# A change to a kernel

A Trainium2 kernel in Tile for eight cores. Each change is traced through the code before it is run; then its result is given, and at the end why.

## The inputs

From the reference program:

~~~python
D_MODEL = 2048
BATCH = 1
SEQ = 256
DEPTH = 2
GRID_W = 64
N_MIXERS = 2
HEAD_DIM = 128
A_HEADS = 16
A_KV_HEADS = 4
ROPE_THETA = 10000.0
A_Q_BLOCK = 128
A_QKV_WIDTH = (A_HEADS + 2 * A_KV_HEADS) * HEAD_DIM
B_GROUPS = ((128, 1), (512, 4), (2048, 16))
B_HEADS_PER_GROUP = 8
B_Q_BLOCK = 64
B_WIDTH = len(B_GROUPS) * B_HEADS_PER_GROUP * HEAD_DIM
B_QKV_WIDTH = 3 * B_WIDTH
REL_BUCKETS = 32
REL_MAX_DISTANCE = 1024
D_FF = 5632
CONV_WIDTH = 3
EPS = 1e-6
NEG_INF = -1e30
N_A_LAYERS = (DEPTH + 1) // 2
N_B_LAYERS = DEPTH // 2
kernel_name = "hybrid_axial_gqa_dilated_convffn_encoder"
_drawn_inputs = setup_float32
def setup_float32(seed: int = 0) -> dict:
    key = jax.random.key(0)
    ks = jax.random.split(key, 16)
    f32 = jnp.float32
    nrm = lambda k, shape, sc: jax.random.normal(k, shape, f32) * sc
    return {
        "x": jax.random.normal(ks[0], (BATCH, SEQ, D_MODEL), f32),
        "a_w_qkv": nrm(ks[1], (N_A_LAYERS, D_MODEL, A_QKV_WIDTH), D_MODEL ** -0.5),
        "a_w_o": nrm(ks[2], (N_A_LAYERS, A_HEADS * HEAD_DIM, D_MODEL), (A_HEADS * HEAD_DIM) ** -0.5),
        "a_q_gain": 1.0 + nrm(ks[3], (N_A_LAYERS, HEAD_DIM), 0.02),
        "a_k_gain": 1.0 + nrm(ks[4], (N_A_LAYERS, HEAD_DIM), 0.02),
        "b_w_qkv": nrm(ks[5], (N_B_LAYERS, D_MODEL, B_QKV_WIDTH), D_MODEL ** -0.5),
        "b_w_o": nrm(ks[6], (N_B_LAYERS, B_WIDTH, D_MODEL), B_WIDTH ** -0.5),
        "rel_bias": nrm(ks[7], (REL_BUCKETS, len(B_GROUPS) * B_HEADS_PER_GROUP), 0.5),
        "mix_norm": 1.0 + nrm(ks[8], (DEPTH, D_MODEL), 0.02),
        "ffn_norm": 1.0 + nrm(ks[9], (DEPTH, D_MODEL), 0.02),
        "w_up": nrm(ks[10], (DEPTH, D_MODEL, 2 * D_FF), D_MODEL ** -0.5),
        "conv_w": nrm(ks[11], (DEPTH, CONV_WIDTH, 2 * D_FF), CONV_WIDTH ** -0.5),
        "conv_b": nrm(ks[12], (DEPTH, 2 * D_FF), 0.01),
        "w_down": nrm(ks[13], (DEPTH, D_FF, D_MODEL), D_FF ** -0.5),
        "final_norm": 1.0 + nrm(ks[14], (D_MODEL,), 0.02),
    }
def setup_float32(seed=0):
    import zlib
    import numpy as np
    out = dict(_drawn_inputs(seed))
    spreads = {}
    factors = {'a_q_gain': 8.0,
     'a_k_gain': 8.0,
     'mix_norm': 8.0,
     'conv_b': 5.507,
     'final_norm': 21.625,
     'ffn_norm': 4.929,
     'rel_bias': 3.565}
    for name, (base, spread) in spreads.items():
        noise = np.random.default_rng([zlib.crc32(name.encode()), seed]).standard_normal(out[name].shape)
        drawn = base * np.exp(spread * noise) if base else spread * noise
        out[name] = __import__('jax').numpy.asarray(drawn.astype(out[name].dtype))
    for name, factor in factors.items():
        out[name] = (out[name] * factor).astype(out[name].dtype)
    return out
def setup_inputs():
    return {k: jnp.asarray(v).astype(jnp.bfloat16) for k, v in setup_float32(0).items()}
~~~

## The kernel

This version passes the check below.

~~~python
import math
import ml_dtypes
import numpy as np
import concourse.bass as bass
from concourse import mybir
BF = mybir.dt.bfloat16
F32 = mybir.dt.float32
F16 = mybir.dt.float16
I32 = mybir.dt.int32
ALU = mybir.AluOpType
ACTF = mybir.ActivationFunctionType
AX = mybir.AxisListType
G8 = [list(range(8))]
ALL = ("core_a", "core_b", "hbm")
EPS = 1e-6
SCALE = 128 ** -0.5
NEG = -1e30
FF = 704
def input_shard_spec():
    return {
        "a_w_o": (None, None, ALL),
        "b_w_o": (None, None, ALL),
        "w_down": (None, ALL, None),
        "ffn_norm": (None, ALL),
        "final_norm": (ALL,),
    }
def _bf(a):
    return np.ascontiguousarray(np.asarray(a, np.float32).astype(ml_dtypes.bfloat16))
def _bucket(rel):
    nb, max_exact = 16, 8
    base = np.where(rel > 0, nb, 0)
    n = np.abs(rel)
    nf = np.maximum(n, 1).astype(np.float32)
    large = max_exact + (
        np.log(nf / np.float32(max_exact)) / np.float32(math.log(1024 / max_exact)) * np.float32(nb - max_exact)
    ).astype(np.int32)
    large = np.minimum(large, nb - 1)
    return base + np.where(n < max_exact, n, large)
def _rope_tables():
    pos = np.arange(256)
    inv = (10000.0 ** (-np.arange(32, dtype=np.float64) / 32)).astype(np.float32)
    rows = (pos // 64).astype(np.float32)[:, None] * inv[None]
    cols = (pos % 64).astype(np.float32)[:, None] * inv[None]
    t = [np.cos(rows), np.cos(cols), -np.sin(rows), -np.sin(cols), np.sin(rows), np.sin(cols)]
    return np.stack(t, axis=1).astype(np.float32)
def kernel(tc, ins, outs):
    nc = tc.nc
    out = outs[0]
    pid = nc.sync.partition_id()
    ident_np = np.eye(128)
    c_ident = nc.inline_tensor(_bf(np.stack([ident_np, ident_np[::-1]], axis=1)), name="c_ident")
    c_identf = nc.inline_tensor(ident_np.astype(np.float32), name="c_identf")
    c_rope = nc.inline_tensor(np.ascontiguousarray(_rope_tables().reshape(2, 128, 6, 32).transpose(1, 0, 2, 3)), name="c_rope")
    delta = np.arange(511) - 255
    oh = np.zeros((32, 512), np.float32)
    oh[_bucket(delta), np.arange(511)] = 1.0
    c_oh = nc.inline_tensor(_bf(oh), name="c_oh")
    mk = np.full((24, 512), NEG, np.float32)
    for g, dil in enumerate((1, 4, 16)):
        ok = (np.abs(delta) <= 64 * dil) & (delta % dil == 0)
        mk[g * 8:(g + 1) * 8, :511][:, ok] = 0.0
    c_mask = nc.inline_tensor(mk, name="c_mask")
    with tc.sbuf_pool(name="const", bufs=1) as cp, tc.sbuf_pool(name="wts", bufs=1) as wp, \
            tc.sbuf_pool(name="big", bufs=1) as bp, tc.sbuf_pool(name="work", bufs=2) as kp, \
            tc.psum_pool(name="ps", bufs=8) as pp, \
            tc.tile_pool(name="dr", bufs=1, space=bass.MemoryType.DRAM) as dp:
        def bank(shape=(128, 512), dt=F32, name="bk"):
            return pp.tile(list(shape), dt, name=name, tag="bk")
        chain = []
        def after(inst, on, why):
            tc.add_manual_dep(inst.ins, on.ins.name, mybir.DependencyInfo(mybir.DependencyClass.Sync, mybir.DependencyReason.DATA), reason=why)
        def load(out_, in_):
            d = nc.sync.dma_start(out=out_, in_=in_)
            if len(chain) >= 3:
                after(d, chain[-3], "pace")
            chain.append(d)
            return d
        ordered = tc.manual_schedule(engines={mybir.EngineType.PE, mybir.EngineType.DVE, mybir.EngineType.Activation, mybir.EngineType.SP})
        ordered.__enter__()
        x_sb = [bp.tile([128, 2048], BF, name=f"x_sb{t}", tag=("A", "A2")[t]) for t in range(2)]
        ident = cp.tile([128, 2, 128], BF, name="ident")
        idb = ident[:, 0, :]
        flip = ident[:, 1, :]
        grow0 = cp.tile([16, 128], BF, name="grow0")
        grow = cp.tile([8, 128], BF, name="grow")
        rope = bp.tile([128, 2, 6, 32], F32, name="rope", tag="oy0")
        gqk = cp.tile([128, 2, 128], BF, name="gqk")
        nc.sync.dma_start(out=x_sb[0][:], in_=ins["x"][0, 0:128, :])
        nc.scalar.dma_start(out=ident[:], in_=c_ident[:, :, :])
        nc.scalar.dma_start(out=grow0[:], in_=ins["mix_norm"][0, :].rearrange("(k p) -> k p", p=128))
        nc.scalar.dma_start(out=gqk[:, 0, :], in_=ins["a_q_gain"][0, :].partition_broadcast(128))
        nc.scalar.dma_start(out=gqk[:, 1, :], in_=ins["a_k_gain"][0, :].partition_broadcast(128))
        nc.scalar.dma_start(out=rope[:], in_=c_rope[:, :, :, :])
        wqa = wp.tile([128, 16, 512], BF, name="wqa", tag="wqa")
        aq = ins["a_w_qkv"]
        kv = pid // 2
        for c in range(4):
            rows = slice(c * 512, (c + 1) * 512)
            ks = slice(c * 4, (c + 1) * 4)
            nc.sync.dma_start(out=wqa[:, ks, 0:256], in_=aq[0, rows, bass.ds(pid * 256, 256)].rearrange("(k p) c -> p k c", p=128))
            nc.sync.dma_start(out=wqa[:, ks, 256:384], in_=aq[0, rows, bass.ds(kv * 128 + 2048, 128)].rearrange("(k p) c -> p k c", p=128))
            nc.sync.dma_start(out=wqa[:, ks, 384:512], in_=aq[0, rows, bass.ds(kv * 128 + 2560, 128)].rearrange("(k p) c -> p k c", p=128))
            if c == 0:
                nc.sync.dma_start(out=x_sb[1][:], in_=ins["x"][0, 128:256, :])
        def small(out_, in_):
            nc.sync.dma_start(out=out_, in_=in_)
        identf = cp.tile([128, 128], F32, name="identf")
        small(identf[:], c_identf[:, :])
        xres = cp.tile([128, 2, 256], BF, name="xres")
        small(xres[:], ins["x"][0, :, bass.ds(pid * 256, 256)].rearrange("(t p) c -> p t c", p=128))
        small(grow[0:4, :], ins["ffn_norm"][:, :].rearrange("l (k p) -> (l k) p", p=128))
        small(grow[4:6, :], ins["mix_norm"][1, bass.ds(pid * 256, 256)].rearrange("(k p) -> k p", p=128))
        small(grow[6:8, :], ins["final_norm"][:].rearrange("(k p) -> k p", p=128))
        onesf = cp.tile([128, 128], F32, name="onesf")
        nc.vector.memset(onesf[:], 1.0)
        oneb = cp.tile([128, 1], BF, name="oneb")
        nc.vector.memset(oneb[:], 1.0)
        nhalf = cp.tile([128, 4], F32, name="nhalf")
        nc.vector.memset(nhalf[:], -0.5)
        dummy = cp.tile([128, 1], F32, name="dummy")
        def preload(func):
            nc.scalar.activation(dummy[:], nhalf[:, 0:1], func)
        idh = cp.tile([128, 128], F16, name="idh")
        nc.vector.tensor_copy(idh[:], idb)
        ssx = cp.tile([128, 2], F32, name="ssx")
        junk = bp.tile([128, 2048], BF, name="junk", tag="hx0")
        xT = [bp.tile([128, 16, 128], BF, name=f"xT{t}", tag=("B", "B2")[t]) for t in range(2)]
        wqs = wqa[:].bitcast(F16)
        gTa = cp.tile([128, 16], F32, name="gTa")
        pq = [bank(), bank()]
        def x_in(t):
            nc.scalar.activation(junk[:], x_sb[t][:], ACTF.Square, accum_out=ssx[:, t:t + 1])
            for gk in range(2):
                pt = bank([128, 8, 128], BF)
                for k in range(8):
                    kb = gk * 8 + k
                    nc.tensor.transpose(pt[:, k, :], x_sb[t][:, kb * 128:(kb + 1) * 128], idb)
                nc.vector.tensor_copy(xT[t][:, gk * 8:(gk + 1) * 8, :], pt[:])
        def qkv_mm(c, t):
            for kb in range(c * 4, c * 4 + 4):
                nc.tensor.matmul(pq[t][:], xT[t][:, kb, :], wqs[:, kb, :], start=kb == 0, stop=kb == 15)
        def fold(c):
            for kb in range(c * 4, c * 4 + 4):
                nc.vector.tensor_scalar(wqs[:, kb, :], wqa[:, kb, :], gTa[:, kb:kb + 1], None, ALU.mult)
        preload(ACTF.Exp)
        x_in(0)
        pg = bank([128, 16], BF)
        nc.tensor.transpose(pg[:], grow0[:], idb[0:16, 0:16])
        nc.vector.tensor_copy(gTa[:], pg[:])
        fold(0)
        qkv_mm(0, 0)
        x_in(1)
        qkv_mm(0, 1)
        cg = bp.tile([128, 2, 3, 128], F32, name="cg", tag="act")
        sg = bp.tile([128, 2, 3, 128], F32, name="sg", tag="qkT")
        for t in range(2):
            for hh in range(3):
                gi = gqk[:, 0 if hh < 2 else 1, :].rearrange("p (a b c) -> p a b c", a=2, b=2)
                cv_ = cg[:, t, hh, :].rearrange("p (a b c) -> p a b c", a=2, b=2)
                sv_ = sg[:, t, hh, :].rearrange("p (a b c) -> p a b c", a=2, b=2)
                for b in range(2):
                    nc.gpsimd.tensor_tensor(cv_[:, :, b, :], rope[:, t, 0:2, :], gi[:, :, b, :], ALU.mult)
                    nc.gpsimd.tensor_tensor(sv_[:, :, b, :], rope[:, t, 2 + 2 * b:4 + 2 * b, :], gi[:, :, 1 - b, :], ALU.mult)
        rstd = cp.tile([128, 2], F32, name="rstd")
        rstd2 = cp.tile([128, 2], F32, name="rstd2")
        fold(1)
        for t in range(2):
            qkv_mm(1, t)
        nc.vector.tensor_scalar(rstd[:], ssx[:], 1.0 / 2048, EPS, ALU.mult, ALU.add)
        nc.vector.reciprocal(rstd2[:], rstd[:])
        nc.vector.tensor_scalar(rstd2[:], rstd2[:], 1.0 / 128, None, ALU.mult)
        nc.gpsimd.tensor_tensor(rstd[:], rstd[:], nhalf[:, 0:2], ALU.pow)
        for c in range(2, 4):
            fold(c)
            for t in range(2):
                qkv_mm(c, t)
        woa = [bp.tile([128, 8, 256], BF, name=f"woa{i}", tag=("A", "A2")[i]) for i in range(2)]
        crow = cp.tile([88, 128], BF, name="crow")
        cw = ins["conv_w"].rearrange("l t n -> (l t) n")
        cb = ins["conv_b"]
        aux = bp.tile([32, 2048], BF, name="aux", tag="B")
        oh_sb = aux[:, 0:512]
        ln = aux[0:24, 512:1024]
        mask_sb = aux[0:24, 1024:2048].bitcast(F32)
        rb = cp.tile([32, 24], BF, name="rb")
        smalls = []
        for gv in range(2):
            for lt in range(6):
                smalls.append((crow[gv * 30 + lt * 5:gv * 30 + lt * 5 + 5, :], cw[lt, bass.ds(pid * FF + gv * 5632, 640)].rearrange("(c p) -> c p", p=128)))
            smalls.append((crow[60:66, gv * 64:(gv + 1) * 64], cw[:, bass.ds(pid * FF + gv * 5632 + 640, 64)]))
            for l in range(2):
                smalls.append((crow[66 + gv * 10 + l * 5:71 + gv * 10 + l * 5, :], cb[l, bass.ds(pid * FF + gv * 5632, 640)].rearrange("(c p) -> c p", p=128)))
            smalls.append((crow[86:88, gv * 64:(gv + 1) * 64], cb[:, bass.ds(pid * FF + gv * 5632 + 640, 64)]))
        smalls += [(oh_sb, c_oh[:, :]), (mask_sb, c_mask[:, :]), (rb[:], ins["rel_bias"][:, :])]
        def some_small(n):
            for _ in range(min(n, len(smalls))):
                small(*smalls.pop(0))
        def load_up(l):
            w = wp.tile([128, 16, 2 * FF], BF, name=f"wup{l}", tag="wup")
            w5 = wp.tile([128, 16, 128], BF, name=f"w5{l}", tag="w5")
            for r in range(8):
                for gv in range(2):
                    load(w[:, r * 2:(r + 1) * 2, gv * FF:(gv + 1) * FF],
                         ins["w_up"][l, r * 256:(r + 1) * 256, bass.ds(pid * FF + gv * 5632, FF)].rearrange("(k p) c -> p k c", p=128))
                    some_small(1)
            return w, w5
        def load_down(l):
            w = wp.tile([128, 6, 2048], BF, name=f"wdn{l}", tag="wdn")
            for c in range(5):
                for h in range(2):
                    load(w[:, c, h * 1024:(h + 1) * 1024], ins["w_down"][l, c * 128:(c + 1) * 128, h * 1024:(h + 1) * 1024])
            load(w[0:64, 5, :], ins["w_down"][l, 640:704, :])
            return w
        for i in range(2):
            for h in range(2):
                load(woa[i][:, h * 4:h * 4 + 4], ins["a_w_o"][0, i * 1024 + h * 512:i * 1024 + h * 512 + 512].rearrange("(k p) c -> p k c", p=128))
                some_small(2)
        wup0 = load_up(0)
        some_small(99)
        qT = bp.tile([128, 3, 256], F32, name="qTa", tag="qTa")
        va = cp.tile([128, 2, 128], F16, name="va")
        cs = cp.tile([128, 2, 3], F32, name="cs")
        scq = cp.tile([128, 2, 2], F32, name="scq")
        nscq = cp.tile([128, 2, 2], F32, name="nscq")
        rq = []
        for t in range(2):
            qk = pq[t][:, 0:384]
            ssh = kp.tile([128, 3], F32, name="ssh")
            for hh in (2, 0, 1):
                nc.scalar.activation(junk[:, hh * 128:(hh + 1) * 128], pq[t][:, hh * 128:(hh + 1) * 128], ACTF.Square, accum_out=ssh[:, hh:hh + 1])
            t1 = kp.tile([128, 3, 128], F32, name="t1", tag="wa")
            nc.vector.tensor_tensor(t1[:], qk.rearrange("p (h d) -> p h d", h=3), cg[:, t], ALU.mult)
            t2 = kp.tile([128, 3, 128], F32, name="t2", tag="wb")
            t2v = t2[:].rearrange("p h (a b c) -> p (h a) b c", a=2, b=2)
            qkv_ = qk.rearrange("p (x b c) -> p x b c", x=6, b=2)
            sgv = sg[:, t].rearrange("p h (a b c) -> p (h a) b c", a=2, b=2)
            for b in range(2):
                nc.vector.tensor_tensor(t2v[:, :, b, :], qkv_[:, :, 1 - b, :], sgv[:, :, b, :], ALU.mult)
            nc.vector.tensor_tensor(t1[:], t1[:], t2[:], ALU.add)
            nc.vector.tensor_scalar(cs[:, t], ssh[:], rstd2[:, t:t + 1], EPS, ALU.mult, ALU.add)
            nc.gpsimd.tensor_tensor(cs[:, t], cs[:, t], nhalf[:, 0:3], ALU.pow)
            rq.append(t1)
        ptq = [bank([128, 3, 128], F32) for _ in range(2)]
        for t in range(2):
            for hh in range(2):
                nc.tensor.transpose(ptq[t][:, hh, :], rq[t][:, hh, :], identf[:])
            nc.scalar.copy(qT[:, 0:2, t * 128:(t + 1) * 128], ptq[t][:, 0:2])
        for t in range(2):
            kk = kp.tile([128, 128], F32, name="kk", tag="dg")
            nc.vector.tensor_scalar(kk[:], rq[t][:, 2, :], cs[:, t, 2:3], rstd[:, t:t + 1], ALU.mult, ALU.mult)
            nc.tensor.transpose(ptq[t][:, 2, :], kk[:], identf[:])
        for t in range(2):
            nc.vector.tensor_scalar(scq[:, t], cs[:, t, 0:2], rstd[:, t:t + 1], SCALE, ALU.mult, ALU.mult)
            nc.scalar.copy(qT[:, 2, t * 128:(t + 1) * 128], ptq[t][:, 2])
        nc.vector.tensor_scalar(nscq[:], scq[:], -1.0, None, ALU.mult)
        for t in range(2):
            nc.scalar.activation(va[:, t, :], pq[t][:, 384:512], ACTF.Copy, scale=rstd[:, t:t + 1])
        def allgather(dst, src, stream):
            with tc.collective(replica_groups=G8, shared_outs=[dst], sems=1, stream=stream) as cc:
                (recv,) = cc.sems
                inc = cc.remote_dma_broadcast_einops(dst, src, remote_sem=recv, repeat="R p f -> S p R f")
                cc.wait_inc(recv, inc, acquire=[dst])
        def alltoall(dst, src, stream):
            with tc.collective(replica_groups=G8, shared_outs=[dst], sems=1, stream=stream) as cc:
                (recv,) = cc.sems
                inc = cc.remote_dma_broadcast_einops(dst, src, remote_sem=recv, rearrange="R p (S f) -> S p R f")
                cc.wait_inc(recv, inc, acquire=[dst])
        psc = [[bank([128, 256], F32) for _ in range(2)] for _ in range(2)]
        pA = [kp.tile([128, 2, 256], F16, name="pA", tag="wa") for _ in range(2)]
        mxA = cp.tile([128, 2, 2], F32, name="mxA")
        lsA = cp.tile([128, 2, 2], F32, name="lsA")
        pTA = [kp.tile([128, 2, 2, 128], F16, name="pT", tag="wb") for _ in range(2)]
        def a_max(t, hh):
            m = mxA[:, t, hh:hh + 1]
            nc.vector.tensor_reduce(m, psc[t][hh][:], AX.X, ALU.max)
            nc.vector.tensor_tensor(m, m, nscq[:, t, hh:hh + 1], ALU.mult)
            nc.scalar.activation(pA[t][:, hh, :], psc[t][hh][:], ACTF.Exp, bias=m, scale=scq[:, t, hh:hh + 1], accum_out=lsA[:, t, hh:hh + 1])
        def a_norm(t, hh):
            nc.vector.reciprocal(lsA[:, t, hh:hh + 1], lsA[:, t, hh:hh + 1])
            nc.vector.tensor_scalar(pA[t][:, hh, :], pA[t][:, hh, :], lsA[:, t, hh:hh + 1], None, ALU.mult)
        oall = [None, None]
        def a_tail(t):
            pt = bank([128, 2, 2, 128], F16)
            for kb in range(2):
                for hh in range(2):
                    nc.tensor.transpose(pt[:, kb, hh, :], pA[t][:, hh, kb * 128:(kb + 1) * 128], idh[:])
            nc.vector.tensor_copy(pTA[t][:, 0], pt[:, 0])
            nc.scalar.copy(pTA[t][:, 1], pt[:, 1])
            po = bank([128, 256], F32)
            for kb in range(2):
                nc.tensor.matmul(po[:], va[:, kb, :], pTA[t][:, kb].rearrange("p h q -> p (h q)"), start=kb == 0, stop=kb == 1)
            osend = kp.tile([128, 256], F16, name="osend", tag="wc")
            nc.vector.tensor_copy(osend[:], po[:])
            orecv = bp.tile([128, 8, 256], F16, name=f"oall{t}", tag=f"oy{t}")
            allgather(orecv[:], osend[:], f"s{t}")
            oall[t] = orecv
        for t in range(2):
            for hh in range(2):
                nc.tensor.matmul(psc[t][hh][:], qT[:, hh, t * 128:(t + 1) * 128], qT[:, 2, :], start=True, stop=True)
        a_max(0, 0)
        a_max(0, 1)
        a_norm(0, 0)
        a_max(1, 0)
        a_norm(0, 1)
        a_max(1, 1)
        a_tail(0)
        a_norm(1, 0)
        a_norm(1, 1)
        a_tail(1)
        preload(ACTF.Silu)
        stok = cp.tile([128, 2], F32, name="stok")
        sinv = cp.tile([128, 2], F32, name="sinv")
        sbc = cp.tile([128, 256], F32, name="sbc")
        nc.vector.tensor_scalar(stok[:].bitcast(I32), rstd[:].bitcast(I32), 0x7F800000, None, ALU.bitwise_and)
        nc.vector.reciprocal(sinv[:], stok[:])
        for t in range(2):
            dg0 = kp.tile([128, 128], F32, name="dg")
            nc.vector.tensor_scalar(dg0[:], identf[:], stok[:, t:t + 1], None, ALU.mult)
            pb0 = bank([128, 128], F32)
            nc.tensor.matmul(pb0[:], onesf[:], dg0[:], start=True, stop=True)
            nc.scalar.copy(sbc[:, t * 128:(t + 1) * 128], pb0[:])
        hres = cp.tile([128, 2, 256], F32, name="hres")
        for t in range(2):
            pr = bank([128, 2, 128], BF)
            for j in range(2):
                nc.tensor.transpose(pr[:, j, :], xres[:, t, j * 128:(j + 1) * 128], idb)
            nc.vector.tensor_copy(hres[:, :, t * 128:(t + 1) * 128], pr[:])
        gT = cp.tile([128, 8], F32, name="gT")
        pg = bank([128, 8], BF)
        nc.tensor.transpose(pg[:], grow[:], idb[0:8, 0:8])
        nc.vector.tensor_copy(gT[:], pg[:])
        def wo_mm(w, xall, nper, t, kb_of):
            ph = [bank([128, 128], F32) for _ in range(2)]
            for j in range(2):
                n = 0
                for r in range(8):
                    for m in range(nper):
                        nc.tensor.matmul(ph[j][:], w(kb_of(r, m))[:, j * 128:(j + 1) * 128], xall[:, r, m * 128:(m + 1) * 128],
                                         start=n == 0, stop=n == 8 * nper - 1)
                        n += 1
            return ph
        def wo_stage(w, xall, nper, t, kb_of, gain_col, stream, hd):
            ph = wo_mm(w, xall, nper, t, kb_of)
            msg = kp.tile([128, 258], F16, name="msg", tag="msgj0")
            sq = kp.tile([128, 2, 128], BF, name="sq", tag="sqj0")
            ts = slice(t * 128, (t + 1) * 128)
            for j in range(2):
                nc.vector.tensor_tensor(hres[:, j, ts], ph[j][:], hres[:, j, ts], ALU.add)
                nc.scalar.activation(sq[:, j, :], hres[:, j, ts], ACTF.Square)
                nc.vector.scalar_tensor_tensor(msg[:, j * 128:(j + 1) * 128], hres[:, j, ts], gT[:, gain_col + j:gain_col + j + 1], sbc[:, ts], ALU.mult, ALU.mult)
            pss = bank([128, 1], F32)
            for j in range(2):
                nc.tensor.matmul(pss[:], sq[:, j, :], oneb[:], start=j == 0, stop=j == 1)
            nc.scalar.copy(msg[:, 256:258].bitcast(F32), pss[:])
            recv = bp.tile([128, 8, 258], F16, name=f"hx{t}", tag=f"hx{t}")
            allgather(recv[:].bitcast(F32), msg[:].bitcast(F32), stream)
            hd.append(recv)
        def rstd_row(recv_ssq, dst_row, t):
            nc.vector.tensor_reduce(dst_row, recv_ssq, AX.X, ALU.add)
            nc.vector.tensor_scalar(dst_row, dst_row, 1.0 / 2048, EPS, ALU.mult, ALU.add)
            nc.gpsimd.tensor_tensor(dst_row, dst_row, nhalf[:, 0:1], ALU.pow)
            nc.vector.tensor_tensor(dst_row, dst_row, sinv[:, t:t + 1], ALU.mult)
        def rstd_diag(dst_row):
            dg = kp.tile([128, 128], F32, name="dg")
            nc.vector.tensor_scalar(dg[:], identf[:], dst_row, None, ALU.mult)
            return dg
        def rstd_bc(dg, dst_col):
            pb = bank([128, 128], F32)
            nc.tensor.matmul(pb[:], onesf[:], dg[:], start=True, stop=True)
            nc.scalar.copy(dst_col, pb[:])
        def ssq_view(recv, off):
            return recv[:, :, off:off + 2].bitcast(F32).rearrange("p r o -> p (r o)")
        def up_stage(l, hx, w):
            rrow = kp.tile([128, 2], F32, name="rrow")
            rbc = kp.tile([128, 256], F32, name="rbc")
            pu = [bank([128, 2, 256], F32) for _ in range(6)]
            def lhs(i, gv, kb):
                if i < 5:
                    return w[0][:, kb, gv * FF + i * 128:gv * FF + (i + 1) * 128]
                return w[1][:, kb, :]
            act = bp.tile([128, 6, 256], F16, name=f"act{l}", tag="act")
            nc.gpsimd.memset(act[64:128, 5, :], 0.0)
            rstd_row(ssq_view(hx[0], 256), rrow[:, 0:1], 0)
            dgs = [rstd_diag(rrow[:, 0:1])]
            for r in range(8):
                for gv in range(2):
                    nc.vector.tensor_copy(w[1][:, 2 * r:2 * r + 2, gv * 64:(gv + 1) * 64], w[0][:, 2 * r:2 * r + 2, gv * FF + 640:gv * FF + 704])
                for i in range(6):
                    for gv in range(2 if i < 5 else 1):
                        for j in range(2):
                            nc.tensor.matmul(pu[i][:, gv, 0:128], lhs(i, gv, 2 * r + j), hx[0][:, r, j * 128:(j + 1) * 128],
                                             start=r == 0 and j == 0 and gv == 0, stop=r == 7 and j == 1, skip_group_check=True)
            rstd_bc(dgs[0], rbc[:, 0:128])
            rstd_row(ssq_view(hx[1], 256), rrow[:, 1:2], 1)
            dgs.append(rstd_diag(rrow[:, 1:2]))
            order = (5, 0, 1, 2, 3, 4)
            st = {}
            def wcol(i, gv, tap):
                if i < 5:
                    col = gv * 30 + l * 15 + tap * 5 + i if tap < 3 else 66 + gv * 10 + l * 5 + i
                else:
                    col = 60 + l * 3 + tap if tap < 3 else 86 + l
                return cvT[:, col:col + 1]
            def conv1(i):
                for gv in range(2 if i < 5 else 1):
                    us = kp.tile([128, 256], F32, name=f"us{gv}")
                    nc.vector.tensor_tensor(us[:], pu[i][:, gv, :], rbc[:], ALU.mult)
                    c = kp.tile([128, 256], F32, name=f"cv{gv}", bufs=3)
                    nc.scalar.activation(c[:], us[:], ACTF.Identity, bias=wcol(i, gv, 3), scale=wcol(i, gv, 1))
                    d = None
                    if i in (0, 1, 2, 3):
                        d = kp.tile([128, 256], F32, name=f"cd{gv}", tag=("wa", "wb")[gv])
                        nc.scalar.activation(d[:], us[:], ACTF.Identity, scale=wcol(i, gv, 2))
                    st[i, gv] = (us, c, d)
            def conv2(i):
                for gv in range(2 if i < 5 else 1):
                    us, c, d = st[i, gv]
                    nc.vector.scalar_tensor_tensor(c[:, 1:256], us[:, 0:255], wcol(i, gv, 0), c[:, 1:256], ALU.mult, ALU.add)
                    if d is not None:
                        nc.gpsimd.tensor_tensor(c[:, 0:255], c[:, 0:255], d[:, 1:256], ALU.add)
                    else:
                        nc.vector.scalar_tensor_tensor(c[:, 0:255], us[:, 1:256], wcol(i, gv, 2), c[:, 0:255], ALU.mult, ALU.add)
            def glu(i):
                c = st[i, 0][1]
                if i < 5:
                    nc.scalar.activation(c[:], c[:], ACTF.Silu)
                    nc.vector.tensor_tensor(act[:, i, :], c[:], st[i, 1][1][:], ALU.mult)
                else:
                    vl = kp.tile([128, 256], F32, name="vl", tag="us1")
                    nc.scalar.activation(c[0:64, :], c[0:64, :], ACTF.Silu)
                    nc.scalar.copy(vl[0:64, :], c[64:128, :])
                    nc.vector.tensor_tensor(act[0:64, 5, :], c[0:64, :], vl[0:64, :], ALU.mult)
            for n, i in enumerate(order):
                for gv in range(2 if i < 5 else 1):
                    for r in range(8):
                        for j in range(2):
                            nc.tensor.matmul(pu[i][:, gv, 128:256], lhs(i, gv, 2 * r + j), hx[1][:, r, j * 128:(j + 1) * 128],
                                             start=False, stop=r == 7 and j == 1, skip_group_check=True)
                    if n == 0 and gv == 0:
                        rstd_bc(dgs[1], rbc[:, 128:256])
                conv1(i)
                if n > 0:
                    conv2(order[n - 1])
                if n > 1:
                    glu(order[n - 2])
            conv2(order[5])
            glu(order[4])
            glu(order[5])
            return act
        def down_mm(j, act, w, pd, cs_):
            for c in cs_:
                for s_ in range(8):
                    nc.tensor.matmul(pd[s_ // 2][:, s_ % 2, :], w[:, c, s_ * 256 + j * 128:s_ * 256 + (j + 1) * 128], act[:, c, :],
                                     start=c == 5 and s_ % 2 == 0, stop=c == 4, skip_group_check=True)
        def down_send(l, j, pd):
            snd = bp.tile([128, 8, 256], F16, name=f"snd{l}{j}", tag="B" if j == 0 else "B2")
            for s2 in range(4):
                if s2 % 2 == 0:
                    nc.scalar.copy(snd[:, 2 * s2:2 * s2 + 2, :], pd[s2][:])
                else:
                    nc.vector.tensor_copy(snd[:, 2 * s2:2 * s2 + 2, :], pd[s2][:])
            rcv = bp.tile([128, 8, 256], F16, name=f"rcv{l}{j}", tag="A" if j == 0 else "A2")
            alltoall(rcv[:], snd[:].rearrange("p s f -> p (s f)"), f"s{j}")
            return rcv
        def down_reduce(j, rcv, gain_col):
            pr = bank([128, 256], F32)
            for r in range(8):
                nc.tensor.matmul(pr[:], idh[:], rcv[:, r, :], start=r == 0, stop=r == 7)
            nc.vector.tensor_tensor(hres[:, j, :], pr[:], hres[:, j, :], ALU.add)
            msg = kp.tile([128, 260], F16, name=f"msgj{j}")
            sq = kp.tile([128, 256], BF, name=f"sqj{j}")
            nc.scalar.activation(sq[:], hres[:, j, :], ACTF.Square)
            nc.vector.scalar_tensor_tensor(msg[:, 0:256], hres[:, j, :], gT[:, gain_col + j:gain_col + j + 1], sbc[:], ALU.mult, ALU.mult)
            return msg, sq
        def ssq_mm(sqs):
            pss = bank([128, 2], F32)
            for t in range(2):
                for j in range(2):
                    nc.tensor.matmul(pss[:, t:t + 1], sqs[j][:, t * 128:(t + 1) * 128], oneb[:], start=j == 0, stop=j == 1)
            return pss
        hx = []
        for t in range(2):
            wo_stage(lambda kb: woa[kb // 8][:, kb % 8], oall[t], 2, t, lambda r, m: 2 * r + m, 0, f"s{t + 2}", hx)
        cvT = cp.tile([128, 88], F32, name="cvT")
        pc = bank([128, 88], BF)
        nc.tensor.transpose(pc[:], crow[:], idb[0:88, 0:88])
        nc.vector.tensor_copy(cvT[:], pc[:])
        pl = bank([24, 512], F32)
        nc.tensor.matmul(pl[:], rb[:], oh_sb, start=True, stop=True)
        nc.vector.tensor_tensor(ln, pl[:], mask_sb, ALU.add)
        wdn = load_down(0)
        nc.gpsimd.memset(wdn[64:128, 5, :], 0.0)
        lines = dp.tile([24, 512], BF, name="lines")
        small(lines[:], ln)
        wqb = wp.tile([128, 16, 9, 128], BF, name="wqb", tag="wqb")
        wqv = wqb[:].rearrange("p (r j) n c -> p r j n c", j=2)
        for j in range(2):
            for j9 in (0, 1, 3, 4, 6, 7, 2, 5, 8):
                load(wqv[:, :, j, j9, :], ins["b_w_qkv"][0, :, bass.ds(pid * 128 + j9 * 1024, 128)].rearrange("(r j p) c -> p r j c", j=2, p=128)[:, :, j, :])
        mflip = cp.tile([128, 3, 384], BF, name="mflip")
        for g in range(3):
            base_ap = lines[bass.ds(pid + g * 8, 1), 0:384]
            small(mflip[:, g, :], bass.AP(base_ap.tensor, base_ap.offset, [[1, 128], [1, 384]], dep_tracking_offset=0))
        wob = wp.tile([128, 24, 256], BF, name="wob", tag="wqa")
        for c in range(4):
            load(wob[:, c * 6:(c + 1) * 6], ins["b_w_o"][0, c * 768:(c + 1) * 768].rearrange("(k p) c -> p k c", p=128))
        act = up_stage(0, hx, wup0)
        preload(ACTF.Exp)
        wup1 = load_up(1)
        pd = [bank([128, 2, 256], F32) for _ in range(4)]
        down_mm(0, act, wdn, pd, (5, 0, 1, 2, 3, 4))
        rcv0 = down_send(0, 0, pd)
        pd = [bank([128, 2, 256], F32) for _ in range(4)]
        down_mm(1, act, wdn, pd, (5, 0, 1, 2))
        msg0, sq0 = down_reduce(0, rcv0, 4)
        hj = [bp.tile([128, 8, 256], F16, name="hj0", tag="hx0"), bp.tile([128, 8, 260], F16, name="hj1", tag="hx1")]
        allgather(hj[0][:].bitcast(F32), msg0[:, 0:256].bitcast(F32), "s2")
        down_mm(1, act, wdn, pd, (3, 4))
        rcv1 = down_send(0, 1, pd)
        wdn = load_down(1)
        pqk = [bank([128, 2, 256], F32) for _ in range(3)]
        pv = [bank([128, 384], F32) for _ in range(2)]
        def qk_mm(j, g, c):
            for r in range(8):
                nc.tensor.matmul(pqk[g][:, c, :], wqb[:, 2 * r + j, 3 * g + c, :], hj[j][:, r, 0:256],
                                 start=j == 0 and c == 0 and r == 0, stop=j == 1 and r == 7, skip_group_check=True)
        def v_mm(j, t):
            for r in range(8):
                nc.tensor.matmul(pv[t][:].rearrange("p (g d) -> p g d", g=3), hj[j][:, r, t * 128:(t + 1) * 128],
                                 wqb[:, 2 * r + j, :, :].rearrange("p (g c) d -> p g c d", c=3)[:, :, 2, :],
                                 start=j == 0 and r == 0, stop=j == 1 and r == 7)
        qk_mm(0, 0, 0)
        qk_mm(0, 0, 1)
        msg1, sq1 = down_reduce(1, rcv1, 4)
        qk_mm(0, 1, 0)
        pss = ssq_mm((sq0, sq1))
        nc.vector.tensor_copy(msg1[:, 256:260].bitcast(F32), pss[:])
        allgather(hj[1][:].bitcast(F32), msg1[:].bitcast(F32), "s3")
        qk_mm(0, 1, 1)
        qk_mm(0, 2, 0)
        qk_mm(0, 2, 1)
        v_mm(0, 0)
        v_mm(0, 1)
        rrow = kp.tile([128, 2], F32, name="rrow")
        rbc = kp.tile([128, 256], F32, name="rbc")
        sv = hj[1][:, :, 256:260].bitcast(F32)
        dgs = []
        for t in range(2):
            rstd_row(sv[:, :, t], rrow[:, t:t + 1], t)
            dgs.append(rstd_diag(rrow[:, t:t + 1]))
        qk_mm(1, 0, 0)
        qk_mm(1, 0, 1)
        for t in range(2):
            rstd_bc(dgs[t], rbc[:, t * 128:(t + 1) * 128])
        rbq = kp.tile([128, 256], F32, name="rbq", tag="cv0", bufs=3)
        nc.vector.tensor_scalar(rbq[:], rbc[:], SCALE, None, ALU.mult)
        qkT = bp.tile([128, 3, 2, 256], F16, name="qkT", tag="qkT")
        vb = bp.tile([128, 2, 3, 128], F16, name="vb", tag="qTa")
        def qk_out(g):
            nc.vector.tensor_tensor(qkT[:, g, 0, :], pqk[g][:, 0, :], rbq[:], ALU.mult)
            nc.vector.tensor_tensor(qkT[:, g, 1, :], pqk[g][:, 1, :], rbc[:], ALU.mult)
        qk_out(0)
        for g in range(1, 3):
            qk_mm(1, g, 0)
            qk_mm(1, g, 1)
            qk_out(g)
        psA = [None, None]
        psB = [None, None]
        pB = [kp.tile([128, 3, 256], F16, name="pB", tag="wa") for _ in range(2)]
        lsB = [None, None]
        def b_scores(t):
            psA[t] = bank([128, 2, 256], F32)
            psB[t] = bank([128, 256], F32)
            for g in range(3):
                dst = psA[t][:, g, :] if g < 2 else psB[t][:]
                nc.tensor.matmul(dst, qkT[:, g, 0, t * 128:(t + 1) * 128], qkT[:, g, 1, :], start=True, stop=False)
                nc.tensor.matmul(dst, flip, mflip[:, g, 128 - 128 * t:384 - 128 * t], start=False, stop=True)
        def b_max(t):
            mx3 = kp.tile([128, 2], F32, name="mx3")
            nc.vector.tensor_reduce(mx3[:, 0:1], psA[t][:], AX.XY, ALU.max)
            nc.vector.tensor_reduce(mx3[:, 1:2], psB[t][:], AX.X, ALU.max)
            mx = kp.tile([128, 1], F32, name="mxB")
            nc.vector.tensor_reduce(mx[:], mx3[:], AX.X, ALU.max)
            nc.vector.tensor_scalar(mx[:], mx[:], -1.0, None, ALU.mult)
            lsB[t] = kp.tile([128, 2], F32, name="lsB")
            nc.scalar.activation(pB[t][:, 0:2, :], psA[t][:], ACTF.Exp, bias=mx[:], accum_out=lsB[t][:, 0:1])
            nc.scalar.activation(pB[t][:, 2, :], psB[t][:], ACTF.Exp, bias=mx[:], accum_out=lsB[t][:, 1:2])
        def b_norm(t):
            l1 = kp.tile([128, 1], F32, name="l1")
            nc.vector.tensor_tensor(l1[:], lsB[t][:, 0:1], lsB[t][:, 1:2], ALU.add)
            nc.vector.reciprocal(l1[:], l1[:])
            nc.vector.tensor_scalar(pB[t][:], pB[t][:], l1[:], None, ALU.mult)
        yall = [None, None]
        def b_tail(t):
            pt = bank([128, 3, 2, 128], F16)
            pT = kp.tile([128, 3, 2, 128], F16, name="pTB", tag="wb")
            for g in range(3):
                for kb in range(2):
                    nc.tensor.transpose(pt[:, g, kb, :], pB[t][:, g, kb * 128:(kb + 1) * 128], idh[:])
            nc.vector.tensor_copy(pT[:, 0:2], pt[:, 0:2])
            nc.scalar.copy(pT[:, 2], pt[:, 2])
            po = bank([128, 3, 128], F32)
            for g in range(3):
                for kb in range(2):
                    nc.tensor.matmul(po[:, g, :], vb[:, kb, g, :], pT[:, g, kb, :], start=kb == 0, stop=kb == 1)
            ysend = kp.tile([128, 384], F16, name="ysend", tag="wc")
            nc.vector.tensor_copy(ysend[:], po[:].rearrange("p g q -> p (g q)"))
            yall[t] = bp.tile([128, 8, 384], F16, name=f"yall{t}", tag=f"oy{t}")
            allgather(yall[t][:], ysend[:], f"s{t}")
        for t in range(2):
            v_mm(1, t)
            nc.scalar.activation(vb[:, t].rearrange("p g d -> p (g d)"), pv[t][:], ACTF.Copy, scale=rrow[:, t:t + 1])
            b_scores(t)
            b_max(t)
            if t == 0:
                b_norm(0)
        b_tail(0)
        b_norm(1)
        b_tail(1)
        preload(ACTF.Silu)
        hx = []
        for t in range(2):
            wo_stage(lambda kb: wob[:, kb], yall[t], 3, t, lambda r, m: m * 8 + r, 2, f"s{t + 2}", hx)
        nc.gpsimd.memset(wdn[64:128, 5, :], 0.0)
        act = up_stage(1, hx, wup1)
        def fdown_mm(t, pd, cs_):
            for c in cs_:
                for s_ in range(8):
                    for j in range(2):
                        nc.tensor.matmul(pd[s_ // 2][:, s_ % 2, j, :], wdn[:, c, s_ * 256 + j * 128:s_ * 256 + (j + 1) * 128], act[:, c, t * 128:(t + 1) * 128],
                                         start=c == 5 and s_ % 2 == 0 and j == 0, stop=c == 4, skip_group_check=True)
        def fsend(t, pd):
            snd = bp.tile([128, 8, 256], F16, name=f"fsnd{t}", tag=("B", "B2")[t])
            for s2 in range(4):
                src = pd[s2][:].rearrange("p s j f -> p s (j f)")
                if s2 % 2 == 0:
                    nc.scalar.copy(snd[:, 2 * s2:2 * s2 + 2, :], src)
                else:
                    nc.vector.tensor_copy(snd[:, 2 * s2:2 * s2 + 2, :], src)
            rcv = bp.tile([128, 8, 256], F16, name=f"frcv{t}", tag=("A", "A2")[t])
            alltoall(rcv[:], snd[:].rearrange("p s f -> p (s f)"), f"s{t}")
            return rcv
        def freduce(t, rcv):
            pr = bank([128, 2, 128], F32)
            ts = slice(t * 128, (t + 1) * 128)
            for r in range(8):
                nc.tensor.matmul(pr[:].rearrange("p j f -> p (j f)"), idh[:], rcv[:, r, :], start=r == 0, stop=r == 7)
            msg = kp.tile([128, 2, 128], F16, name="msgf", tag="msgj0")
            sq = kp.tile([128, 2, 128], BF, name="sqf", tag="sqj0")
            for j in range(2):
                nc.vector.tensor_tensor(hres[:, j, ts], pr[:, j, :], hres[:, j, ts], ALU.add)
                nc.scalar.activation(sq[:, j, :], hres[:, j, ts], ACTF.Square)
                nc.vector.scalar_tensor_tensor(msg[:, j, :], hres[:, j, ts], gT[:, 6 + j:7 + j], sbc[:, ts], ALU.mult, ALU.mult)
            fin = kp.tile([128, 258], F16, name="fin", tag="wc")
            pf = bank([128, 2, 128], F16)
            for j in range(2):
                nc.tensor.transpose(pf[:, j, :], msg[:, j, :], idh[:])
            pss = bank([128, 1], F32)
            for j in range(2):
                nc.tensor.matmul(pss[:], sq[:, j, :], oneb[:], start=j == 0, stop=j == 1)
            nc.vector.tensor_copy(fin[:, 0:256], pf[:].rearrange("p j f -> p (j f)"))
            nc.scalar.copy(fin[:, 256:258].bitcast(F32), pss[:])
            frecv = bp.tile([128, 8, 258], F16, name=f"frecv{t}", tag=f"hx{t}")
            allgather(frecv[:].bitcast(F32), fin[:].bitcast(F32), f"s{t + 2}")
            return frecv
        def fout(t, frecv):
            fr = kp.tile([128, 1], F32, name="fr")
            rstd_row(ssq_view(frecv, 256), fr[:], t)
            osb = bp.tile([128, 2048], BF, name=f"osb{t}", tag=("oy0", "oy1")[t])
            nc.vector.tensor_scalar(osb[:].rearrange("p (r f) -> p r f", r=8), frecv[:, :, 0:256], fr[:], None, ALU.mult)
            nc.sync.dma_start(out=out[0, t * 128:(t + 1) * 128, :], in_=osb[:])
        pd = [bank([128, 2, 2, 128], F32) for _ in range(4)]
        fdown_mm(0, pd, (5, 0, 1, 2, 3, 4))
        rcv0 = fsend(0, pd)
        pd = [bank([128, 2, 2, 128], F32) for _ in range(4)]
        fdown_mm(1, pd, (5, 0, 1, 2))
        fr0 = freduce(0, rcv0)
        fdown_mm(1, pd, (3, 4))
        rcv1 = fsend(1, pd)
        fout(0, fr0)
        fr1 = freduce(1, rcv1)
        fout(1, fr1)
        ordered.__exit__(None, None, None)
~~~

## The check

Each version is built for the chip and then run in the instruction-level simulator with its race detector on. The run must end, and the outputs must be finite and agree with the reference within bounds. A version can fail by a data race, a semaphore race, a deadlock, NaN or inf, wrong values, a read of memory that it has not written, or a refusal by the build. The simulator fills memory that was never written with NaN and refuses most reads of bytes that still belong to an earlier tile. Tile gives a tile its slot at its first write; tiles of one tag take their slots in the order in which the code first writes them, while other ready work may be reordered; a deadlock over slots is found when the kernel is built. The race detector takes semaphore waits and drains, with what follows from them, as order. Queue order serves between TensorE's matmuls and transposes, except in the row-tile case below; on another engine it does not order a compute instruction's write after an earlier compute instruction's read, whatever the distance. It also counts as data races, when nothing orders them, two engines on one PSUM bank and 32-partition quadrant, reads included; two matmuls from different row tiles of one tiling mode into one bank and quadrant; and two Pool instructions in which different Q7 cores both read or both write the same 16 partitions, the cores being counted from each operand's start partition. A wait on an engine's compute instruction covers its earlier compute instructions. Most reads of SBUF or PSUM bytes last written under another tensor's name are refused, padding included.

## Change 1, to the kernel above

~~~diff
--- before.py
+++ after.py
@@ -69,12 +69,16 @@
         chain = []
         def after(inst, on, why):
             tc.add_manual_dep(inst.ins, on.ins.name, mybir.DependencyInfo(mybir.DependencyClass.Sync, mybir.DependencyReason.DATA), reason=why)
-        def load(out_, in_):
+        def load(out_, in_, depth=3):
             d = nc.sync.dma_start(out=out_, in_=in_)
-            if len(chain) >= 3:
-                after(d, chain[-3], "pace")
+            if len(chain) >= depth:
+                after(d, chain[-depth], "pace")
             chain.append(d)
             return d
+        gates = {}
+        def opens(name, inst):
+            for d in gates.pop(name, []):
+                after(d, inst, name)
         ordered = tc.manual_schedule(engines={mybir.EngineType.PE, mybir.EngineType.DVE, mybir.EngineType.Activation, mybir.EngineType.SP})
         ordered.__enter__()
         x_sb = [bp.tile([128, 2048], BF, name=f"x_sb{t}", tag=("A", "A2")[t]) for t in range(2)]
@@ -200,9 +204,11 @@
             w5 = wp.tile([128, 16, 128], BF, name=f"w5{l}", tag="w5")
             for r in range(8):
                 for gv in range(2):
-                    load(w[:, r * 2:(r + 1) * 2, gv * FF:(gv + 1) * FF],
+                    d = load(w[:, r * 2:(r + 1) * 2, gv * FF:(gv + 1) * FF],
                          ins["w_up"][l, r * 256:(r + 1) * 256, bass.ds(pid * FF + gv * 5632, FF)].rearrange("(k p) c -> p k c", p=128))
-                    some_small(1)
+                    if l == 0 and r >= 6:
+                        gates.setdefault("up0", []).append(d)
+                    some_small(2)
             return w, w5
         def load_down(l):
             w = wp.tile([128, 6, 2048], BF, name=f"wdn{l}", tag="wdn")
@@ -370,7 +376,7 @@
             nc.scalar.copy(dst_col, pb[:])
         def ssq_view(recv, off):
             return recv[:, :, off:off + 2].bitcast(F32).rearrange("p r o -> p (r o)")
-        def up_stage(l, hx, w):
+        def up_stage(l, hx, w, mid=None):
             rrow = kp.tile([128, 2], F32, name="rrow")
             rbc = kp.tile([128, 256], F32, name="rbc")
             pu = [bank([128, 2, 256], F32) for _ in range(6)]
@@ -380,17 +386,21 @@
                 return w[1][:, kb, :]
             act = bp.tile([128, 6, 256], F16, name=f"act{l}", tag="act")
             nc.gpsimd.memset(act[64:128, 5, :], 0.0)
-            rstd_row(ssq_view(hx[0], 256), rrow[:, 0:1], 0)
-            dgs = [rstd_diag(rrow[:, 0:1])]
             for r in range(8):
                 for gv in range(2):
                     nc.vector.tensor_copy(w[1][:, 2 * r:2 * r + 2, gv * 64:(gv + 1) * 64], w[0][:, 2 * r:2 * r + 2, gv * FF + 640:gv * FF + 704])
                 for i in range(6):
                     for gv in range(2 if i < 5 else 1):
                         for j in range(2):
-                            nc.tensor.matmul(pu[i][:, gv, 0:128], lhs(i, gv, 2 * r + j), hx[0][:, r, j * 128:(j + 1) * 128],
-                                             start=r == 0 and j == 0 and gv == 0, stop=r == 7 and j == 1, skip_group_check=True)
+                            mm = nc.tensor.matmul(pu[i][:, gv, 0:128], lhs(i, gv, 2 * r + j), hx[0][:, r, j * 128:(j + 1) * 128],
+                                                  start=r == 0 and j == 0 and gv == 0, stop=r == 7 and j == 1, skip_group_check=True)
+                            opens(f"up{l}", mm)
+                if r == 1:
+                    rstd_row(ssq_view(hx[0], 256), rrow[:, 0:1], 0)
+                    dgs = [rstd_diag(rrow[:, 0:1])]
             rstd_bc(dgs[0], rbc[:, 0:128])
+            if mid is not None:
+                mid()
             rstd_row(ssq_view(hx[1], 256), rrow[:, 1:2], 1)
             dgs.append(rstd_diag(rrow[:, 1:2]))
             order = (5, 0, 1, 2, 3, 4)
@@ -406,7 +416,8 @@
                     us = kp.tile([128, 256], F32, name=f"us{gv}")
                     nc.vector.tensor_tensor(us[:], pu[i][:, gv, :], rbc[:], ALU.mult)
                     c = kp.tile([128, 256], F32, name=f"cv{gv}", bufs=3)
-                    nc.scalar.activation(c[:], us[:], ACTF.Identity, bias=wcol(i, gv, 3), scale=wcol(i, gv, 1))
+                    bias = wcol(i, gv, 3) if i == 5 else 0.0
+                    nc.scalar.activation(c[:], us[:], ACTF.Identity, bias=bias, scale=wcol(i, gv, 1))
                     d = None
                     if i in (0, 1, 2, 3):
                         d = kp.tile([128, 256], F32, name=f"cd{gv}", tag=("wa", "wb")[gv])
@@ -420,16 +431,21 @@
                         nc.gpsimd.tensor_tensor(c[:, 0:255], c[:, 0:255], d[:, 1:256], ALU.add)
                     else:
                         nc.vector.scalar_tensor_tensor(c[:, 0:255], us[:, 1:256], wcol(i, gv, 2), c[:, 0:255], ALU.mult, ALU.add)
+            def silu(i):
+                c = st[i, 0][1]
+                if i < 5:
+                    nc.scalar.activation(c[:], c[:], ACTF.Silu, bias=wcol(i, 0, 3))
+                else:
+                    nc.scalar.activation(c[0:64, :], c[0:64, :], ACTF.Silu)
+                    vl = kp.tile([128, 256], F32, name="vl", tag="us1")
+                    nc.scalar.copy(vl[0:64, :], c[64:128, :])
+                    st[i, 1] = vl
             def glu(i):
                 c = st[i, 0][1]
                 if i < 5:
-                    nc.scalar.activation(c[:], c[:], ACTF.Silu)
-                    nc.vector.tensor_tensor(act[:, i, :], c[:], st[i, 1][1][:], ALU.mult)
+                    nc.vector.scalar_tensor_tensor(act[:, i, :], st[i, 1][1][:], wcol(i, 1, 3), c[:], ALU.add, ALU.mult)
                 else:
-                    vl = kp.tile([128, 256], F32, name="vl", tag="us1")
-                    nc.scalar.activation(c[0:64, :], c[0:64, :], ACTF.Silu)
-                    nc.scalar.copy(vl[0:64, :], c[64:128, :])
-                    nc.vector.tensor_tensor(act[0:64, 5, :], c[0:64, :], vl[0:64, :], ALU.mult)
+                    nc.vector.tensor_tensor(act[0:64, 5, :], c[0:64, :], st[i, 1][0:64, :], ALU.mult)
             for n, i in enumerate(order):
                 for gv in range(2 if i < 5 else 1):
                     for r in range(8):
@@ -438,13 +454,17 @@
                                              start=False, stop=r == 7 and j == 1, skip_group_check=True)
                     if n == 0 and gv == 0:
                         rstd_bc(dgs[1], rbc[:, 128:256])
+                if n > 1:
+                    silu(order[n - 2])
                 conv1(i)
+                if n > 1:
+                    glu(order[n - 2])
                 if n > 0:
                     conv2(order[n - 1])
-                if n > 1:
-                    glu(order[n - 2])
+            silu(order[4])
             conv2(order[5])
             glu(order[4])
+            silu(order[5])
             glu(order[5])
             return act
         def down_mm(j, act, w, pd, cs_):
@@ -482,29 +502,33 @@
         for t in range(2):
             wo_stage(lambda kb: woa[kb // 8][:, kb % 8], oall[t], 2, t, lambda r, m: 2 * r + m, 0, f"s{t + 2}", hx)
         cvT = cp.tile([128, 88], F32, name="cvT")
-        pc = bank([128, 88], BF)
-        nc.tensor.transpose(pc[:], crow[:], idb[0:88, 0:88])
-        nc.vector.tensor_copy(cvT[:], pc[:])
-        pl = bank([24, 512], F32)
-        nc.tensor.matmul(pl[:], rb[:], oh_sb, start=True, stop=True)
-        nc.vector.tensor_tensor(ln, pl[:], mask_sb, ALU.add)
+        lines = dp.tile([24, 512], BF, name="lines")
+        def mid0():
+            pc = bank([128, 88], BF)
+            nc.tensor.transpose(pc[:], crow[:], idb[0:88, 0:88])
+            nc.vector.tensor_copy(cvT[:], pc[:])
+            pl = bank([24, 512], F32)
+            nc.tensor.matmul(pl[:], rb[:], oh_sb, start=True, stop=True)
+            nc.vector.tensor_tensor(ln, pl[:], mask_sb, ALU.add)
+            small(lines[:], ln)
         wdn = load_down(0)
         nc.gpsimd.memset(wdn[64:128, 5, :], 0.0)
-        lines = dp.tile([24, 512], BF, name="lines")
-        small(lines[:], ln)
+        act = up_stage(0, hx, wup0, mid0)
         wqb = wp.tile([128, 16, 9, 128], BF, name="wqb", tag="wqb")
         wqv = wqb[:].rearrange("p (r j) n c -> p r j n c", j=2)
         for j in range(2):
             for j9 in (0, 1, 3, 4, 6, 7, 2, 5, 8):
-                load(wqv[:, :, j, j9, :], ins["b_w_qkv"][0, :, bass.ds(pid * 128 + j9 * 1024, 128)].rearrange("(r j p) c -> p r j c", j=2, p=128)[:, :, j, :])
+                src = ins["b_w_qkv"][0, :, bass.ds(pid * 128 + j9 * 1024, 128)].rearrange("(r j p) c -> p r j c", j=2, p=128)
+                for h in range(2):
+                    load(wqv[:, h * 4:h * 4 + 4, j, j9, :], src[:, h * 4:h * 4 + 4, j, :], depth=4)
         mflip = cp.tile([128, 3, 384], BF, name="mflip")
         for g in range(3):
             base_ap = lines[bass.ds(pid + g * 8, 1), 0:384]
             small(mflip[:, g, :], bass.AP(base_ap.tensor, base_ap.offset, [[1, 128], [1, 384]], dep_tracking_offset=0))
         wob = wp.tile([128, 24, 256], BF, name="wob", tag="wqa")
         for c in range(4):
-            load(wob[:, c * 6:(c + 1) * 6], ins["b_w_o"][0, c * 768:(c + 1) * 768].rearrange("(k p) c -> p k c", p=128))
-        act = up_stage(0, hx, wup0)
+            d = load(wob[:, c * 6:(c + 1) * 6], ins["b_w_o"][0, c * 768:(c + 1) * 768].rearrange("(k p) c -> p k c", p=128))
+            gates.setdefault("qkv1", []).append(d)
         preload(ACTF.Exp)
         wup1 = load_up(1)
         pd = [bank([128, 2, 256], F32) for _ in range(4)]
@@ -522,8 +546,10 @@
         pv = [bank([128, 384], F32) for _ in range(2)]
         def qk_mm(j, g, c):
             for r in range(8):
-                nc.tensor.matmul(pqk[g][:, c, :], wqb[:, 2 * r + j, 3 * g + c, :], hj[j][:, r, 0:256],
+                mm = nc.tensor.matmul(pqk[g][:, c, :], wqb[:, 2 * r + j, 3 * g + c, :], hj[j][:, r, 0:256],
                                  start=j == 0 and c == 0 and r == 0, stop=j == 1 and r == 7, skip_group_check=True)
+                if j == 1:
+                    opens("qkv1", mm)
         def v_mm(j, t):
             for r in range(8):
                 nc.tensor.matmul(pv[t][:].rearrange("p (g d) -> p g d", g=3), hj[j][:, r, t * 128:(t + 1) * 128],
~~~

### Trace

1. The hunks, in order.
   - `load` gains `depth=3`. `gates` and `opens` are new, giving manual edges from SP loads to a later instruction.
   - `load_up(0)`: loads with `r >= 6` join gate "up0". `some_small(1)` becomes `some_small(2)`.
   - `up_stage` gains `mid`. The first `rstd_row`/`rstd_diag` moves into the loop at `r == 1`, and the first matmul opens the gate.
   - `conv1`: the bias is 0.0 for i < 5. `silu(i)` is split out of `glu(i)`. `vl` (pool `kp`, tag "us1") now belongs to `silu`.
   - The loop order becomes silu(n-2), conv1(n), glu(n-2), conv2(n-1), and the tail is reordered.
   - `cvT`, `pl`, `ln` and the `lines` store move into `mid0`. `up_stage(0)` precedes the `wqb` loads, which are halved with depth 4.
   - `wob` loads join gate "qkv1", opened by the first `qk_mm` with j == 1.

2. Pacing. `if len(chain) >= depth: after(d, chain[-depth], ...)`: the k-th load waits on an older load, at most four back. Every edge points backwards on SP, so the chain alone makes no cycle.

3. Small loads. The list has 2·(6+1+2+1) = 20 entries plus 3, which is 23. The `woa` loop takes 4·2 = 8, leaving 15. Two per wup load exhausts them at the eighth load (r = 3, gv = 1). All of `crow`, `aux` and `rb` is therefore issued before the loads with r = 6 block SP. That question closes.

4. Gate "up0": can the first up matmul need something queued on SP behind the gated loads? It reads `w[0][:, 0, 0:128]` (r = 0, ungated) and `hx[0]`. `hx[0]` comes from `woa`, whose loads are before `load_up(0)`, and from the allgathers. The engine that issues the collective's remote DMAs is not printed, so nothing rests on it here. DVE copies for r = 6 wait on the gated loads, but the opening matmul (r = 0, i = 0) precedes any use of those copies. No cycle appears in the printed lines.

5. Gate "qkv1": the first `qk_mm(1, 0, 0)` needs `hj[1]`, `wqb` and `wdn` of layer 0. All of their loads precede `wob` on SP. `load_up(1)` and `load_down(1)` sit behind it, and are read only in layer 1. This closes on the printed order.

6. `mid0`. `cvT` is written before the first `wcol` use, since `mid()` stands before the second pass. PSUM tag "bk" has eight slots: `pu` holds 6, `pb` from `rstd_bc` is the seventh, `pc` the eighth, and `pl` takes the slot that `pb` frees through `nc.scalar.copy(dst_col, pb[:])`, which is ahead on ACT. `aux` (tag "B") is released after the `lines` store, before `snd00` needs the slot. `lines` is stored before the `mflip` loads in SP order, and the tile is tracked. This holds.

7. Arithmetic of the new bias. For i < 5, c = us·w1 plus taps, then `Silu(c + bias0)`. The Trainium skill's ScalarE page gives func(scale·in + bias), so a bias column is legal. The value half is `(c1 + bias1) * silu`, with scalar column and two SBUF tensors. For i = 5 the bias stays in `conv1`. The values agree with the former form. `conv2(order[n-2])` ran at trip n-1, so `silu(order[n-2])` at trip n reads a finished c.

8. Slots of tag "us1" in `kp`, with `bufs=2`. Users are `us = kp.tile(..., name=f"us{gv}")` for gv = 1, and `vl` with `tag="us1"`. That the name serves as tag is shown by `rbq`'s `tag="cv0", bufs=3`, and by us0 and us1 needing separate pairs for the passing loop to run. The trips, with order = (5, 0, 1, 2, 3, 4):
   - n = 0, i = 5: gv 0 only, so us0 only.
   - n = 1, i = 0: us0 and us1. us1(0) takes the first slot. `conv2(5)` ends the trip.
   - n = 2: `silu(5)` comes first, and `nc.scalar.copy(vl[0:64, :], ...)` on ACT gives `vl` the second slot. Then `conv1(1)` reaches gv = 1, where `nc.vector.tensor_tensor(us[:], pu[i][:, gv, :], rbc[:], ...)` needs a third slot.

9. Can either slot be free at that write? us1(0) is still to be read by `conv2(0)`: `nc.vector.scalar_tensor_tensor(c[:, 1:256], us[:, 0:255], ...)`, which trip n = 2 runs after `conv1(1)`. `vl` is still to be read by `glu(5)`: `nc.vector.tensor_tensor(act[0:64, 5, :], c[0:64, :], st[i, 1][0:64, :], ...)`, also after `conv1(1)`. Both readers are on DVE, and DVE is among the engines of `tc.manual_schedule`, so neither can be moved ahead of the waiting us1(1) write.

10. Could us1(1) be written before `vl` instead, taking the free slot? Tiles of one tag are first written in code order, and `vl` is now first. `vl`'s own write depends on c(5), finished at n = 1, so nothing holds it back, and in any case us1(1) may not overtake it.

11. The former order compared: us1(0), us1(1), then `conv2(0)` freeing a slot, then `vl` in `glu(5)`, read at once, so us1(2) found it free. At most two were ever live at a write. Now three are.

12. Other tags at the same trip. us0: two slots for n-1 and n, with n-2 released by `conv2` at n-1. cv0 has 3: at n = 2 tiles 5, 0 and 1 are live, and tile 5 is released by `glu(5)` before n = 3 writes its own. cv1 has fewer. "wa"/"wb" for d: at n = 3, d(0) was released at n = 2 by the Pool add. These fit; only "us1" overflows.

13. Weighing: the edges are DVE write of us1(1) → release of us1(0) or `vl` → a DVE read queued behind that write. It is closed on every schedule and met in `up_stage(0)`. A cycle over slots is found while the kernel is built, before any race or value could show. The forecast is a deadlock on tag "us1".

Verdict before the run: it deadlocks (chance of passing: 3 in 100).

### Result

The version deadlocked.

~~~text
concourse.bass_interp.DeadlockException: Deadlock detected!
Tile act1_1754 (needed by I-1755, InstMemset from kernel.py::388) is waiting for a slot of tag 'act' of pool 'big' (bufs=1); all of that tag's slots are held by act0_617.
Tile wdn1_1317 (needed by I-1745, InstMemset from kernel.py::650) is waiting for a slot of tag 'wdn' of pool 'wts' (bufs=1); all of that tag's slots are held by wdn0_596.
Tile us1_943 (needed by I-944, InstTensorTensor from kernel.py::417) is waiting for a slot of tag 'us1' (without tag= or offset=, a tile's tag is its name) of pool 'work' (bufs=2); all of that tag's slots are held by us1_894, vl_935.
If the tiles on a line above must be live at the same time, raise bufs= for their tag or give some of them another tag.
Core 0, ins I-946, InstActivation from kernel.py::420 deadlocked waiting for instruction I-944, InstTensorTensor from kernel.py::417 to complete in instruction I-946
Core 0, ins I-948, InstActivation from kernel.py::424 deadlocked waiting for instruction I-944, InstTensorTensor from kernel.py::417 to complete in instruction I-948
Core 0, ins I-948, InstActivation from kernel.py::424 deadlocked waiting for instruction I-946, InstActivation from kernel.py::420 to start in instruction I-948
Core 0, ins I-949, InstTensorTensor from kernel.py::448 deadlocked waiting for instruction I-944, InstTensorTensor from kernel.py::417 to start in instruction I-949
Core 0, ins I-950, InstTensorScalarPtr from kernel.py::429 deadlocked waiting for instruction I-949, InstTensorTensor from kernel.py::448 to start in instruction I-950
Core 0, ins I-951, InstTensorTensor from kernel.py::431 deadlocked waiting for instruction I-950, InstTensorScalarPtr from kernel.py::429 to complete in instruction I-951
Core 0, ins I-952, InstTensorScalarPtr from kernel.py::429 deadlocked waiting for instruction I-950, InstTensorScalarPtr from kernel.py::429 to start in instruction I-952
[cut]
~~~

## Trying a fix

Steps 8 and 9 found this: us1_943 waits while us1_894 and vl_935 hold both slots. `silu(5)` set it off by writing `vl` early. `vl` needs a slot outside us1; cv1 has three, equal in size, and one is spare then. The message is cut.

~~~diff
--- before.py
+++ after.py
@@ -438,5 +438,5 @@
                 else:
                     nc.scalar.activation(c[0:64, :], c[0:64, :], ACTF.Silu)
-                    vl = kp.tile([128, 256], F32, name="vl", tag="us1")
+                    vl = kp.tile([128, 256], F32, name="vl", tag="cv1", bufs=3)
                     nc.scalar.copy(vl[0:64, :], c[64:128, :])
                     st[i, 1] = vl
~~~

At n = 2, cv1 holds c(0), `vl` and c(1), exactly three. `glu(5)` frees `vl` before n = 3 writes c(2), and `glu(0)` frees the next slot before n = 4. The us1 tag then holds two at most, and no space is added. The remaining risk is a fault in the gates or in `mid0` that the deadlock hid; steps 4 to 6 found none, so a pass is likelier. Chance of passing: 82 in 100.

The patched version passed the check.

The run confirms that `vl` in tag `cv1` removes the wait, and that both gates, `mid0` and the bias split pass together; it proves none of them alone. The patched version was not run on a chip. The patch cures the fault for the check and keeps the whole change. It gives up the spare `cv1` slot: at n = 3, `c(2)` has to wait for `glu(5)` to release `vl`. No other place shows the slip.

## Why change 1 failed

The deciding rule: a tile waits for a slot of its tag, as the message reports, and a slot is released only after every access to the tile that holds it. A releasing read queued behind that wait on a manually ordered engine closes the cycle when no other slot of the tag can come free. In the passing kernel the `tag="us1"` line stood in `glu`, after `conv2` had freed a slot and just before its own reader.

On a chip. The build stops while the instructions are being ordered, so no program exists and nothing reaches a chip.

The trace in hindsight. The forecast of a deadlock was right, and by the right cause. Steps 8 to 10 decided it, and they hold. Recounted for step 3: 23 small loads, 8 taken in the `woa` loop, 15 left, gone at the eighth `load_up(0)` load.

Step 4 left open which engine issues the collective's remote DMA. Step 8 inferred that a tile's tag is its name; the message says so. The patched version keeps both gates, `mid0` and the bias split and passes, so steps 4 to 7 hid no fault that this check finds; which engine issues the remote DMA stays open.

To carry over. When a change moves a tile's first write or its last access past another tile's first write of the same tag, count the live tiles of the tag at every first write against `bufs`. Where the count is over, find whether the freeing access can run before the waiting write: on a manually ordered engine it cannot if it is queued behind that write or behind anything that depends on it.
